# A change to a kernel

A Trainium2 kernel in raw Bass. Each change is traced through the code before it is run; then its result is given, and at the end why.

## The inputs

From the reference program:

~~~python
D_MODEL = 1024
BATCH = 1
SEQ = 256
DEPTH = 4
N_MIXERS = 3
N_MLA = (DEPTH + 2) // 3
N_MOBA = (DEPTH + 1) // 3
N_SSD = DEPTH // 3
NORM_EPS = 1e-6
NEG_INF = -1e30
MAX_POS_OFFSET = 4096
MLA_HEADS = 16
MLA_Q_RANK = 256
MLA_KV_RANK = 256
MLA_NOPE = 128
MLA_ROPE = 64
MLA_V = 128
ROPE_BASE = 10000.0
ATTN_QBLOCK = 128
MOBA_HEADS = 8
MOBA_HEAD_DIM = D_MODEL // MOBA_HEADS
MOBA_BLOCK = 256
MOBA_TOPK = 3
MOBA_QCHUNK = 16
REL_BUCKETS = 32
REL_MAX_DIST = 128
SSD_INNER = 2 * D_MODEL
SSD_HEAD_DIM = 64
SSD_HEADS = SSD_INNER // SSD_HEAD_DIM
SSD_GROUPS = 2
SSD_HEADS_PER_GROUP = SSD_HEADS // SSD_GROUPS
SSD_STATE = 128
SSD_CONV = 4
SSD_CONV_DIM = SSD_INNER + 2 * SSD_GROUPS * SSD_STATE
SSD_IN_DIM = SSD_INNER + SSD_CONV_DIM + SSD_HEADS
SSD_CHUNK = 128
MLP_HIDDEN = 4 * D_MODEL
kernel_name = 'hybrid_mla_moba_ssd_trunk'
~~~

The reference program's inputs, by name, type and shape:

~~~text
x: float32 [1, 256, 1024]
positions: int32 [1, 256]
norm_mix: float32 [4, 1024]
norm_mlp: float32 [4, 1024]
norm_final: float32 [1024]
rel_bias: float32 [32, 8]
mla_w_in: float32 [2, 1024, 576]
mla_q_norm: float32 [2, 256]
mla_w_uq: float32 [2, 256, 3072]
mla_kv_norm: float32 [2, 256]
mla_w_ukv: float32 [2, 256, 4096]
mla_w_o: float32 [2, 2048, 1024]
moba_w_qkv: float32 [1, 1024, 3072]
moba_w_o: float32 [1, 1024, 1024]
ssd_w_in: float32 [1, 1024, 4640]
ssd_conv_w: float32 [1, 4, 2560]
ssd_conv_b: float32 [1, 2560]
ssd_dt_bias: float32 [1, 32]
ssd_a_log: float32 [1, 32]
ssd_d: float32 [1, 32]
ssd_norm: float32 [1, 2048]
ssd_w_out: float32 [1, 2048, 1024]
mlp_w1: float32 [4, 1024, 4096]
mlp_w2: float32 [4, 4096, 1024]
~~~

## The kernel

This version passes the check below. Parts that the changes do not touch are left out, as marked.

~~~python
import math
from contextlib import ExitStack
import numpy as np
import concourse.bass as bass
from concourse import mybir
F32 = mybir.dt.float32
F32R = mybir.dt.float32r
I32 = mybir.dt.int32
ALU = mybir.AluOpType
ACT = mybir.ActivationFunctionType
AX = mybir.AxisListType
P = 128
SEQ = 256
T = SEQ // P
DM = 1024
KD = DM // P
DEPTH = 4
EPS = 1e-6
NEG = -1e30
HID = 4 * DM
CH = 256
NCH = HID // CH
# ... lines 23 to 28 stand in the diff
MOBA_H, MOBA_D = 8, 128
MOBA_SCALE = MOBA_D ** -0.5
BUCKETS, MAX_DIST = 32, 128
# ... lines 32 to 34 left out
ZT = SSD_IN // P
# ... lines 36 to 40 left out
def shape_constants():
# ... lines 42 to 51 left out
        half = BUCKETS // 2
# ... lines 53 to 55 left out
    upper = (i[None, :] >= i[:, None]).astype(np.float32)
    return {"c_ident": np.eye(P, dtype=np.float32), "c_mask": mask, "c_invfreq": inv.astype(np.float32)[None, :],
            "c_onehot": onehot, "c_upper": upper}
class Jobs:
    def __init__(self, bank_ready, bank_free):
        self.bank_ready, self.bank_free = bank_ready, bank_free
        self.at = {}
# ... lines 63 to 65 left out
    def add(self, key, bank=None, ready=None, freed=None):
        b = (self.last + 1) % 4 if bank is None else bank
        self.last = b
        if ready is None:
            self.n_ready[b] += 1
            ready = (self.bank_ready[b], self.n_ready[b])
        if freed is None:
            self.n_free[b] += 1
            freed = (self.bank_free[b], self.n_free[b])
        assert key not in self.at, key
        self.at[key] = (b, ready, freed, self.prev_freed[b])
        self.prev_freed[b] = freed
def build(nc, A, out, stages):
    ctx = ExitStack()
    with ctx:
        def sb(name, shape, dt=F32, c=ctx):
            return c.enter_context(nc.sbuf_tensor(name, shape, dt))
        def sem(name):
            return ctx.enter_context(nc.semaphore(name))
        kinds = [s[0] for s in stages]
        NN = len(stages) + 1
        raw = sb("raw", [P, SLOTS, UNIT])
        whi = sb("whi", [P, SLOTS, UNIT], F32R)
        wlo = sb("wlo", [P, SLOTS, UNIT], F32R)
        x = sb("x", [P, T, DM])
        xn = sb("xn", [P, T, DM])
        gbc = sb("gbc", [P, DM])
        hhi = sb("hhi", [P, KD, SEQ], F32R)
        hlo = sb("hlo", [P, KD, SEQ], F32R)
# ... lines 95 to 102 stand in the diff
        bank = [ctx.enter_context(nc.psum_tensor(f"bank{b}", [P, 512], F32)) for b in range(4)]
        raw_loaded = [sem(f"raw_loaded{s}") for s in range(SLOTS)]
        w_hi_done = [sem(f"w_hi_done{s}") for s in range(SLOTS)]
        w_split = [sem(f"w_split{s}") for s in range(SLOTS)]
        w_used = [sem(f"w_used{s}") for s in range(SLOTS)]
        bank_ready = [sem(f"bank_ready{b}") for b in range(4)]
        bank_free = [sem(f"bank_free{b}") for b in range(4)]
        ident_loaded = sem("ident_loaded")
        mask_loaded = sem("mask_loaded")
        x_loaded = [sem(f"x_loaded{t}") for t in range(T)]
        x_ready = sem("x_ready")
        gain_loaded = sem("gain_loaded")
        ssq_done = sem("ssq_done")
        ms_done = sem("ms_done")
        rstd_done = sem("rstd_done")
        xn_done = sem("xn_done")
        pool_const = sem("pool_const")
        h_hi_done = sem("h_hi_done")
        acc_done = sem("acc_done")
        relu_done = sem("relu_done")
        usq_done = sem("usq_done")
# ... lines 124 to 129 stand in the diff
        c_ssq = sb("c_ssq", [P, 2, T, 2])
        c_ms = sb("c_ms", [P, 2, T, 2])
        c_rstd = sb("c_rstd", [P, 2, T, 2])
# ... lines 133 to 135 left out
        rinv = sb("rinv", [P, 2, 2])
        crows = sb("crows", [P, P])
        drow = sb("drow", [ZT, 2])
# ... lines 139 to 144 stand in the diff
        g_ms = sb("g_ms", [P, SSD_G, T])
        g_rstd = sb("g_rstd", [P, SSD_G, T])
        kp = sb("kp", [P, T, 4, ROPE])
# ... lines 148 to 181 left out
        with ExitStack() as stage:
            xsT = sb("xsT", [P, ZT, SEQ], F32, stage)
            BT = sb("BT", [P, SSD_G, SEQ], F32, stage)
            CT = sb("CT", [P, SSD_G, SEQ], F32, stage)
# ... lines 186 to 198 left out
        if "ssd" in kinds:
            (ssd_loaded, upper_loaded, acs_stored, dt_abs, dt_exp, dt_u, dt_ln, dt_out, da_done, acs_done, dec_io,
             drows_done, conv_done, silu_done, dec_diff, dec_exp, dec_ready, dx_done, g_done, gsq_done, gadd_done,
             ghi_done, glo_done, gms_done, grstd_done, ssd_half, tokv_done) = (sem(n) for n in (
# ... lines 203 to 205 left out
            dec_loaded = [sem(f"dec_loaded{b}") for b in range(4)]
        at_sems = {L: {n: sem(f"{n}_{L}") for n in ("scores_masked", "exp_done", "probs_normed", "o_hi_done")}
                   for kind, L, i in stages if kind in ("mla", "moba")}
        mla_sems = {L: {n: sem(f"{n}_{L}") for n in
                        ("c_ssq_done", "c_ms_done", "c_rstd_done", "cn_done", "c_hi_done", "kp_done", "q_roped")}
                    for kind, L, i in stages if kind == "mla"}
        rope_loaded = sem("rope_loaded")
        qkvg_loaded = sem("qkvg_loaded")
        ang_done = sem("ang_done")
        sin_done = sem("sin_done")
        bias_dram = nc.dram_tensor("bias_rows", (MOBA_H, P, 384), F32, kind="Internal").ap()
        rel_loaded = sem("rel_loaded")
        brow_stored = sem("brow_stored")
        bias_loaded = sem("bias_loaded")
        units, first = [], {}
# ... lines 221 to 227 left out
        def used(key):
            return w_used[first[key] % SLOTS], first[key] // SLOTS + 1
        jobs = Jobs(bank_ready, bank_free)
# ... lines 231 to 257 left out
        def plan_mla_piece(L, i, g, q):
# ... lines 259 to 271 left out
            if q == 3:
                jobs.add(("v", L, g, 0))
                jobs.add(("v", L, g, 1), ready=used(("ukv", L, g)))
        def plan_mla(j, L, i):
            w_in = A["mla_w_in"][i]
            M = mla_sems[L]
            unit(("cq", L), KD, QR, cols(w_in, 0, QR))
# ... lines 279 to 286 stand in the diff
            if bias_in_mla and j == 0:
                jobs.add("bias")
            for q in range(4):
                plan_mla_piece(L, i, 0, q)
            plan_attn(L, MLA_H, lambda h: plan_mla_piece(L, i, h // 4 + 1, h % 4) if h < MLA_H - MLA_GRP else None,
                      A["mla_w_o"][i])
# ... lines 293 to 342 left out
        for j, (kind, L, i) in enumerate(stages):
# ... lines 344 to 351 left out
            if kind == "ssd":
                plan_ssd(L)
        last_units = {}
        for j, (kind, L, i) in enumerate(stages):
            last_units[j] = {"mla": ("wo", L, MLA_H // 2 - 1), "moba": ("wo", L, MOBA_H // 2 - 1),
                             "mlp": ("down", L, NCH - 1), "ssd": ("so", L, 7)}[kind]
        raw_count, seen = [], [0] * SLOTS
        for n, (a, b, srcs) in enumerate(units):
            seen[n % SLOTS] += 16 * len(srcs)
            raw_count.append(seen[n % SLOTS])
        def hi_lo(key):
            a, b, _ = units[first[key]]
            s = first[key] % SLOTS
            return (whi[:, s, :a * b].rearrange("p (a b) -> p a b", a=a),
                    wlo[:, s, :a * b].rearrange("p (a b) -> p a b", a=a))
        def wait_unit(te, key):
            te.wait_ge(w_split[first[key] % SLOTS], first[key] // SLOTS + 1)
        def open_job(te, key):
            b, _, _, before = jobs.at[key]
            if before:
                te.wait_ge(*before)
            return bank[b]
        def job_ready(eng, key):
            eng.wait_ge(*jobs.at[key][1])
            return bank[jobs.at[key][0]]
        def ready(key):
# ... lines 378 to 380 left out
        def job_copied(eng, key):
            eng.wait_ge(*jobs.at[key][2])
        split_to = {"act": 0, "dve": 0}
        def act_splits(act, key, ahead=AHEAD):
            while split_to["act"] < min(first.get(key, key) + ahead + 1, len(units)):
                n = split_to["act"]
                s, k = n % SLOTS, n // SLOTS
                e = units[n][0] * units[n][1]
                act.wait_ge(raw_loaded[s], raw_count[n])
                if k:
                    act.wait_ge(w_used[s], k)
                nc.scalar.activation(whi[:, s, :e], raw[:, s, :e], ACT.Copy).then_inc(w_hi_done[s], 1)
                split_to["act"] += 1
        def dve_splits(dve, key, ahead=AHEAD):
            while split_to["dve"] < min(first.get(key, key) + ahead + 1, len(units)):
                n = split_to["dve"]
                s, k = n % SLOTS, n // SLOTS
                e = units[n][0] * units[n][1]
                dve.wait_ge(w_hi_done[s], k + 1)
                nc.vector.tensor_tensor(wlo[:, s, :e], raw[:, s, :e], whi[:, s, :e].bitcast(F32),
                                        ALU.subtract).then_inc(w_split[s], 1)
                split_to["dve"] += 1
        dve_count = [0]
        def link(dve, ins):
            dve_count[0] += 1
            ins.then_inc(dve_seq, 1)
            dve.wait_ge(dve_seq, dve_count[0])
        def pair(hi, lo, *index):
            return hi[index], lo[index]
        def mm3(ps, lhs, rhs, start, stop):
            nc.tensor.matmul(ps, lhs[0], rhs[0], start=start, stop=False)
            nc.tensor.matmul(ps, lhs[0], rhs[1], start=False, stop=False)
            return nc.tensor.matmul(ps, lhs[1], rhs[0], start=False, stop=stop)
        def tok(t):
            return slice(t * P, (t + 1) * P)
        def x_value(j, t):
            return (j - 1) * 2 * T + 2 * (t + 1)
        def wait_x(eng, j, t):
            if j == 0:
                eng.wait_ge(x_loaded[t], 16)
            else:
                eng.wait_ge(x_ready, x_value(j, t))
        def act_sumsq(act, j, t):
            wait_x(act, j, t)
            if j * T + t:
                act.wait_ge(ssq_done, j * T + t)
            nc.scalar.activation(junk[:], x[:, t, :], ACT.Square,
                                 accum_out=ssq[:, j * T + t:j * T + t + 1]).then_inc(ssq_done, 1)
        def act_tr(act, j, t):
            for half in range(2):
# ... lines 431 to 444 stand in the diff
        def dve_scale_half(dve, j, t, half):
            n = slice(512 * half, 512 * half + 512)
            if j:
                dve.wait_ge(x_ready, (j - 1) * 2 * T + 2 * t + half + 1)
            else:
                dve.wait_ge(x_loaded[t], 16)
# ... lines 451 to 470 stand in the diff
                nc.vector.tensor_tensor(hlo[:, 4 * half:4 * half + 4, tok(t)],
                                        bank[jobs.at["tr", j, t, half][0]][:].rearrange("p (k n) -> p k n", k=4),
# ... lines 473 to 487 stand in the diff
                dve_residual(dve, j - 1, 1, [1])
                dve_tr(dve, j, 1, [0])
                dve_scale_half(dve, j, 1, 1)
                dve_tr(dve, j, 1, [1])
            else:
                dve_residual(dve, j - 1, 1)
                if j < len(stages):
                    dve_tr(dve, j, 0)
                dve_scale_x(dve, j, 1)
                if j < len(stages):
                    dve_tr(dve, j, 1)
        def dve_square_rstd(dve, j):
            dve.wait_ge(ssq_done, (j + 1) * T)
# ... lines 501 to 506 stand in the diff
                pool.wait_ge(ms_done, norm_index[j] * T + t + 1)
                nc.gpsimd.tensor_tensor(rstd[:, c:c + 1], ms[:, c:c + 1], neghalf[:, 0:1], ALU.pow).then_inc(rstd_done, 1)
        def deferred(j):
            return j < len(stages) and stages[j][0] == "mlp"
        def pe_tr(te, j, t, halves=(0, 1)):
            for half in halves:
                te.wait_ge(xn_done, 2 * (j * T + t) + half + 1)
                ps = open_job(te, ("tr", j, t, half))
                for k in range(4):
                    kk = 4 * half + k
                    mm = nc.tensor.transpose(ps[:, k * P:(k + 1) * P], xn[:, t, kk * P:(kk + 1) * P], ident[:])
                mm.then_inc(ready(("tr", j, t, half)), 1)
        def tile_ready(te, j, t, halves=(0, 1)):
# ... lines 520 to 530 stand in the diff
            w = hi_lo(key)
            for m, ks in parts or [(m, range(KD)) for m in range((width + P - 1) // P)]:
                c = slice(m * P, min((m + 1) * P, width))
                for k in ks:
                    mm = mm3(ps[0:c.stop - c.start, m * SEQ:(m + 1) * SEQ],
                             (w[0][:, k, c], w[1][:, k, c]), (hhi[:, k, :], hlo[:, k, :]), k == 0, k == KD - 1)
            if (m + 1) * P >= width and KD - 1 in ks:
                mm.then_inc(used(key)[0], 1)
# ... lines 539 to 557 left out
        def pe_out(te, key, lhs, first_unit, last_unit, tiles=range(T)):
            wait_unit(te, key)
            wh, wl = hi_lo(key)
            for t in tiles:
# ... lines 562 to 575 left out
                if t == T - 1:
                    mm.then_inc(used(key)[0], 1)
# ... lines 578 to 585 left out
        def dve_residual(dve, j, t, halves=(0, 1)):
            for half in halves:
                if 2 * t + half < 3:
                    dve.wait_ge(acc_done, acc_rounds[j] + 1 + t)
                else:
                    dve.wait_ge(*used(last_units[j]))
                n = slice(512 * half, 512 * half + 512)
                if stages[j][0] == "ssd":
                    ins = nc.vector.scalar_tensor_tensor(out=x[:, t, n], in0=acc[t][half][:],
                                                         scalar=g_rstd[:, 1, t:t + 1], in1=x[:, t, n],
                                                         op0=ALU.mult, op1=ALU.add)
                elif stages[j][0] == "mlp":
                    ins = nc.vector.scalar_tensor_tensor(out=x[:, t, n], in0=acc[t][half][:],
                                                         scalar=rstd[:, j * T + t:j * T + t + 1], in1=x[:, t, n],
                                                         op0=ALU.mult, op1=ALU.add)
                else:
                    ins = nc.vector.tensor_tensor(x[:, t, n], acc[t][half][:], x[:, t, n], ALU.add)
                ins.then_inc(x_ready, 1)
        norm_index, n_full = {}, 0
# ... lines 605 to 609 left out
        for j, (kind, L, i) in enumerate(stages):
# ... lines 611 to 659 left out
        for kind, L, i in stages:
# ... lines 661 to 663 left out
        def pe_attn(te, j, L, heads, qk, qk_waits, v_of, v_waits, piece):
            R = at_sems[L]
# ... lines 666 to 671 left out
            for h in range(heads + 2):
                if h < heads:
# ... lines 674 to 676 left out
                    for t in range(T):
                        dst = ps[:, 0:P] if t == 0 else ps[:, P:3 * P]
# ... lines 679 to 707 left out
        def act_attn(act, L, heads, piece, ahead):
            R = at_sems[L]
            for h in range(heads + 3):
# ... lines 711 to 714 left out
                if h < heads:
                    s = h % 2
                    act.wait_ge(R["scores_masked"], h + 1)
                    nc.scalar.activation(P_sb[:, s, 0:P], S_sb[:, s, 0:P], ACT.Exp, bias=nmx[:, s, 0:1],
                                         accum_out=rsum[:, s, 0:1])
                    nc.scalar.activation(P_sb[:, s, P:3 * P], S_sb[:, s, P:3 * P], ACT.Exp, bias=nmx[:, s, 1:2],
                                         accum_out=rsum[:, s, 1:2]).then_inc(R["exp_done"], 1)
# ... lines 722 to 730 left out
        def dve_attn(dve, L, heads, scale, mask_of, piece, ahead):
            R = at_sems[L]
# ... lines 733 to 758 left out
        def pe_mla_piece(te, L, g, q):
            s = g % 2
            HW, KW = NOPE + ROPE, NOPE + VD
            if q == 0:
# ... lines 763 to 765 left out
                for t in range(T):
                    dst = ps[:, t * 256:(t + 1) * 256].rearrange("p (h d) -> p h d", h=MLA_GRP)
# ... lines 768 to 770 left out
                mm.then_inc(ready(("qpe", L, g)), 1)
            if q == 1:
                wh, wl = hi_lo(("uq", L, g))
                for pr in range(2):
# ... lines 775 to 780 left out
                    mm.then_inc(ready(("qn", L, g, pr)), 1)
            if q == 2:
# ... lines 783 to 788 left out
                mm.then_inc(ready(("qpT", L, g)), 1)
                wait_unit(te, ("ukv", L, g))
                wh, wl = hi_lo(("ukv", L, g))
                for pr in range(2):
# ... lines 793 to 798 left out
                    mm.then_inc(ready(("kn", L, g, pr)), 1)
            if q == 3:
                wh, wl = (w.rearrange("p k (h d) -> p k h d", h=MLA_GRP) for w in hi_lo(("ukv", L, g)))
                for t in range(T):
                    ps = open_job(te, ("v", L, g, t))
                    dst = ps[:].rearrange("p (h d) -> p h d", h=MLA_GRP)
# ... lines 805 to 807 left out
                    mm.then_inc(ready(("v", L, g, t)), 1)
        def act_mla_piece(act, L, g, q):
# ... lines 810 to 812 left out
            if q == 1:
                for pr in range(2):
                    ps = job_ready(act, ("qn", L, g, pr))
                    nc.scalar.activation(qT[:, s, 2 * pr:2 * pr + 2, :], ps[:].rearrange("p (h n) -> p h n", h=2),
                                         ACT.Copy).then_inc(freed(("qn", L, g, pr)), 1)
            if q == 2 and g == 0:
                act_splits(act, ("ukv", L, g))
            if q == 3:
                for t in range(T):
                    ps = job_ready(act, ("v", L, g, t))
                    nc.scalar.activation(v_sb[:, s, t, :], ps[:], ACT.Copy).then_inc(freed(("v", L, g, t)), 1)
        def dve_rope(dve, t, heads, src, src_freed, dst, done, dup):
# ... lines 825 to 838 left out
            nc.vector.tensor_tensor(dst, a, b, ALU.add).then_inc(done, 1)
# ... lines 840 to 856 left out
                    nc.vector.tensor_copy(kT[:, s, 2 * pr:2 * pr + 2, :],
                                          ps[:].rearrange("p (h n) -> p h n", h=2)).then_inc(freed(("kn", L, g, pr)), 1)
        def pe_mla(te, j, L):
# ... lines 860 to 885 stand in the diff
                for b in range(4):
                    mm = nc.tensor.transpose(ps[:, b * P:(b + 1) * P], cn[:, t, b * P:(b + 1) * P], ident[:])
                mm.then_inc(ready(("ct", L, t)), 1)
            te.wait_ge(M["kp_done"], T)
            ps = open_job(te, ("kpT", L))
# ... lines 891 to 895 left out
            mm.then_inc(ready(("kpT", L)), 1)
# ... lines 897 to 910 left out
                    lambda h: [("v", L, h // 4, 0), ("v", L, h // 4, 1)] if h % 4 == 0 else [],
                    lambda te, h: pe_mla_piece(te, L, h // 4 + 1, h % 4) if h < MLA_H - MLA_GRP else None)
        def act_mla(act, j, L, i):
# ... lines 914 to 919 stand in the diff
                    if t or n:
# ... lines 921 to 927 stand in the diff
                                     ACT.Copy).then_inc(M["c_hi_done"], 1)
            ps = job_ready(act, ("kpT", L))
            nc.scalar.activation(kpT[:].rearrange("p a n -> p (a n)"), ps[:], ACT.Copy).then_inc(freed(("kpT", L)), 1)
            for q in range(4):
                act_mla_piece(act, L, 0, q)
            act_attn(act, L, MLA_H, lambda act, h: act_mla_piece(act, L, h // 4 + 1, h % 4)
                     if h < MLA_H - MLA_GRP else None, lambda h: 2)
        def dve_mla(dve, j, L, i):
# ... lines 936 to 941 stand in the diff
                                        ALU.add).then_inc(M["c_ms_done"], 1)
            dve.wait_ge(qkvg_loaded, 64)
            for t in range(T):
                dve.wait_ge(M["c_rstd_done"], t + 1)
                for n in range(2):
                    c = slice(256 * n, 256 * (n + 1))
                    nc.vector.scalar_tensor_tensor(out=cn[:, t, c], in0=bank[jobs.at["c", L, t][0]][:, c],
                                                   scalar=c_rstd[:, i, t, n:n + 1], in1=qkvg[:, i, c], op0=ALU.mult,
                                                   op1=ALU.mult).then_inc(M["cn_done"], 1)
# ... lines 951 to 955 left out
            for t in range(T):
                dve.wait_ge(M["c_hi_done"], t + 1)
                nc.vector.tensor_tensor(clo[:, :, tok(t)], bank[jobs.at["ct", L, t][0]][:].rearrange("p (b n) -> p b n", b=4),
                                        chi[:, :, tok(t)].bitcast(F32), ALU.subtract).then_inc(freed(("ct", L, t)), 1)
# ... lines 960 to 968 left out
        def pool_mla(pool, L, i):
            M = mla_sems[L]
            for t in range(T):
# ... lines 972 to 984 stand in the diff
                mm.then_inc(used(key)[0], 1)
        def pe_moba_piece(te, L, h):
            if h >= 4 and h % 2 == 0:
                for t in range(T):
                    pe_moba_v(te, L, h, t)
# ... lines 990 to 992 left out
        def act_moba_piece(act, L, h):
            for p in {0: (0, 1), 4: (2,), 6: (3,)}.get(h, ()):
                key = ("mv", L, p)
                if p == 0:
                    act_splits(act, key)
                ps = job_ready(act, key)
                nc.scalar.activation(v_sb[:, p % 2, :, 0:256], ps[:].rearrange("p (t n) -> p t n", t=T),
                                     ACT.Copy).then_inc(freed(key), 1)
            key = ("mqk", L, h)
            ps = job_ready(act, key)
# ... lines 1003 to 1009 stand in the diff
                    lambda h, t: v_sb[:, (h // 2) % 2, t, (h % 2) * P:(h % 2 + 1) * P],
                    lambda h: [("mv", L, h // 2)],
# ... lines 1012 to 1023 left out
        def pe_bias(te):
# ... lines 1025 to 1027 left out
            nc.tensor.matmul(ps[0:MOBA_H, 0:384], relx[:], onehot[:], start=True, stop=True).then_inc(ready("bias"), 1)
# ... lines 1029 to 1034 left out
        def pool_bias_load(pool, j):
            pool.wait_ge(brow_stored, 16)
            wait_x(pool, j, T - 1)
            for dst, off, n in ((bias[:, :, P:3 * P], P - 1, 2 * P), (bias[:, :, 0:P], 2 * P - 1, P)):
                src = bass.AP(bias_dram.tensor, off, [[383, P], [P * 384, MOBA_H], [1, n]])
                pool.dma_start(dst, src).then_inc(bias_loaded, 16)
        DT, EXP, U, LN, DD, DEC, DTO, ACS = range(8)
        def pe_ssd(te, j, L):
# ... lines 1043 to 1050 left out
            nc.tensor.transpose(ps[:, P:P + ZT], drows[:].rearrange("p a b -> p (a b)"),
                                ident[0:ZT, 0:ZT]).then_inc(ready("scol"), 1)
            for n in range(10):
                if n:
                    proj(("cv", n))
                if n == 4:
# ... lines 1057 to 1063 left out
                    mm.then_inc(ready("tokv"), 1)
# ... lines 1065 to 1071 left out
                    mm.then_inc(ready("cb"), 1)
# ... lines 1073 to 1075 left out
                    mm.then_inc(ready("Btok"), 1)
            job_copied(te, "Btok")
            def ydiag(q, c):
# ... lines 1079 to 1084 left out
                mm.then_inc(ready(("yd", q, c)), 1)
            def sums(g):
# ... lines 1087 to 1092 left out
                mm.then_inc(ready(("ss", g)), 1)
            for q in range(5):
                if q < 4:
                    te.wait_ge(silu_done, 2 + 2 * q + 2)
                    for c in range(T):
# ... lines 1098 to 1100 left out
                        mm.then_inc(ready(("xT", q, c)), 1)
# ... lines 1102 to 1135 left out
        def act_ssd(act, j, L):
# ... lines 1137 to 1148 left out
            dst = [BT, CT] + [xsT[:, 2 * n:2 * n + 2, :] for n in range(ZT // 2)]
# ... lines 1150 to 1152 left out
            for n in range(10):
# ... lines 1154 to 1164 left out
                if n == 1:
                    act.wait_ge(acs_done, 1)
                    for i in range(2):
                        ins = nc.scalar.activation(v[:, DEC, tok(i)], v[:, ACS, tok(i)], ACT.Exp,
                                                   bias=v[:, ACS, P - 1:P] if i == 0 else 0.0,
                                                   scale=-1.0 if i == 0 else 1.0).then_inc(dec_io, 1)
# ... lines 1171 to 1188 left out
            def gate_hi(n):
                if n >= 2:
                    act.wait_ge(*used(("so", L, n - 2)))
                for i in range(2):
                    ins = nc.scalar.activation(ghi[:, n % 2, i, :], gy[:, n % 2, i, :], ACT.Copy,
                                               scale=scol[:, 100 + 2 * n + i:101 + 2 * n + i])
# ... lines 1195 to 1224 left out
        def dve_ssd(dve, j, L):
# ... lines 1226 to 1319 left out
            for q in range(5):
# ... lines 1321 to 1348 left out
                if q == 3:
                    dve.wait_ge(grstd_done, 1)
                    for t in range(T):
                        if t == 0:
                            dve.wait_ge(acc_done, acc_rounds[j] - 1)
                        else:
                            dve.wait_ge(*used(("so", L, 3)))
# ... lines 1356 to 1360 left out
                if q < 4:
# ... lines 1362 to 1366 left out
                    nc.vector.tensor_tensor(y_sb[:, 1, :].rearrange("p (h d) -> p h d", h=8),
                                            ps[:].rearrange("p (h d) -> p h d", h=8),
                                            tokv[:, 5, hs].unsqueeze(2).to_broadcast([P, 8, SSD_HD]),
                                            ALU.mult).then_inc(freed(("yo", q)), 1)
# ... lines 1371 to 1386 left out
        def pool_ssd(pool, j, L):
            def load(q):
                for c in range(T):
                    b = (2 * q + c) % 4
                    if q >= 2:
                        pool.wait_ge(*jobs.at["yd", q - 2, c][1])
# ... lines 1393 to 1399 left out
            for n in range(8):
# ... lines 1401 to 1405 left out
                else:
                    if g:
                        pool.wait_ge(*jobs.at["ss", 0][1])
# ... lines 1409 to 1411 left out
                if n == 7 or n == 3:
                    pool.wait_ge(*jobs.at["ss", g][2])
# ... lines 1414 to 1432 left out
        def act_angles(act):
            act.wait_ge(ang_done, 1)
            nc.scalar.activation(csn[:, :, 1, 0, :], ang[:, 2], ACT.Sin, scale=-1.0).then_inc(sin_done, 1)
# ... lines 1436 to 1438 left out
        block = ctx.enter_context(nc.Block())
        @block.sync
        def _(sp):
# ... lines 1442 to 1449 stand in the diff
                    kind, L, _ = stages[j]
                    src = A["norm_mlp" if kind == "mlp" else "norm_mix"][L:L + 1, :]
                sp.dma_start(gbc[:], src.to_broadcast([P, DM])).then_inc(gain_loaded, 16)
# ... lines 1453 to 1460 stand in the diff
                if n in stage_unit:
                    gains(stage_unit[n] + 1)
                if k:
                    sp.wait_ge(w_split[s], k)
                w = b // len(srcs)
                for i, src in enumerate(srcs):
# ... lines 1467 to 1475 stand in the diff
            pool.wait_ge(pool_const, 1)
            nc.gpsimd.memset(relx[BUCKETS:BUCKETS + 1, :], 1.0).then_inc(pool_const, 1)
            pool.wait_ge(pool_const, 2)
# ... lines 1479 to 1481 left out
            pool.wait_ge(pool_const, 4)
            pool.dma_start(pos_i[:], A["positions"].rearrange("o (t p) -> p (o t)", p=P),
                           allow_slow_non_contiguous=True).then_inc(rope_loaded, 16)
# ... lines 1485 to 1490 stand in the diff
                               A["mla_kv_norm"][i:i + 1, :].to_broadcast([P, KVR])).then_inc(qkvg_loaded, 16)
            pool.dma_start(relx[0:BUCKETS, :], A["rel_bias"]).then_inc(rel_loaded, 16)
            pool.dma_start(onehot[:], A["c_onehot"]).then_inc(rel_loaded, 16)
            if "ssd" in kinds:
                for n, (dst, src) in enumerate((
                        (crows[0:80, :], A["ssd_conv_w"][0].rearrange("k (t p) -> (k t) p", p=P)),
                        (crows[80:100, :], A["ssd_conv_b"][0].rearrange("(t p) -> t p", p=P)),
                        (crows[100:116, :], A["ssd_norm"][0].rearrange("(t p) -> t p", p=P)),
                        (drow[:], A["ssd_d"][0].rearrange("(t a) -> t a", a=2)),
# ... lines 1500 to 1505 stand in the diff
            for j in range(NN):
                if j and j in norm_index:
                    pool_norm(pool, j)
                if j < NN - 1 and stages[j][0] == "moba":
                    pool_bias_load(pool, j)
                if j < NN - 1 and stages[j][0] == "ssd":
# ... lines 1512 to 1517 left out
        def _(act):
            for j, (kind, L, i) in enumerate(stages):
# ... lines 1520 to 1522 left out
                if kind == "mlp":
                    act_mlp(act, j, L)
                if kind == "ssd":
                    act_ssd(act, j, L)
                if kind == "mla":
# ... lines 1528 to 1545 stand in the diff
                    dve_ssd(dve, j, L)
                if kind == "mla":
# ... lines 1548 to 1555 stand in the diff
            pe_tr(te, 0, 0)
            for j, (kind, L, i) in enumerate(stages):
                if kind == "mlp":
                    pe_mlp(te, j, L)
                if kind == "ssd":
# ... lines 1561 to 1581 left out
~~~

## The check

Each version is built for the chip and then run in the instruction-level simulator with its race detector on. The run must end, and the outputs must be finite and agree with the reference within bounds. A version can fail by a data race, a semaphore race, a deadlock, NaN or inf, wrong values, a read of memory that it has not written, or a refusal by the build. The simulator fills memory that was never written with NaN and refuses most reads of bytes that still belong to an earlier tile.

## Change 1, to the kernel above

~~~diff
--- before.py
+++ after.py
@@ -23,6 +23,7 @@
 SLOTS = 4
 UNIT = 2048
 AHEAD = 3
+FIRST = 2
 MLA_H, NOPE, ROPE, VD, QR, KVR = 16, 128, 64, 128, 256, 256
 MLA_GRP = 4
 MLA_SCALE = (NOPE + ROPE) ** -0.5
@@ -95,8 +96,8 @@
         ident = sb("ident", [P, P])
         mask = sb("mask", [P, 384])
         junk = sb("junk", [P, DM])
-        ssq = sb("ssq", [P, NN * T])
-        ms = sb("ms", [P, NN * T])
+        ssq = sb("ssq", [P, NN * T + 1])
+        ms = sb("ms", [P, NN * T + 1])
         rstd = sb("rstd", [P, NN * T])
         neghalf = sb("neghalf", [P, 4])
         acc = [[ctx.enter_context(nc.psum_tensor(f"acc{t}{h}", [P, 512], F32)) for h in range(2)] for t in range(T)]
@@ -124,6 +125,14 @@
         uhi_done = sem("uhi_done")
         ulo_done = sem("ulo_done")
         out_stored = sem("out_stored")
+        last_gained = sem("last_gained")
+        rows_scaled = sem("rows_scaled")
+        half_scaled = sem("half_scaled")
+        first_loaded = [sem(f"first_loaded{n}") for n in range(FIRST)]
+        first_hi_done = sem("first_hi_done")
+        first_split = sem("first_split")
+        gain_ones = sem("gain_ones")
+        gain_spread = sem("gain_spread")
         dve_seq = sem("dve_seq")
         csn = sb("csn", [P, T, 2, 2, ROPE // 2])
         qkvg = sb("qkvg", [P, 2, QR + KVR])
@@ -139,6 +148,7 @@
         drows = sb("drows", [ZT, 2, SSD_HD])
         scol = sb("scol", [P, P + ZT])
         upper = sb("upper", [P, P])
+        onesrow = upper[0:1, :]
         ones = sb("ones", [P, 1])
         headc = sb("headc", [SSD_H, 4])
         tokv = sb("tokv", [P, 6, SSD_H])
@@ -279,8 +289,8 @@
             unit(("ckv", L), KD, KVR, cols(w_in, QR, QR + KVR))
             unit(("kpe", L), KD, ROPE, cols(w_in, QR + KVR, QR + KVR + ROPE))
             jobs.add(("c", L, 0), freed=(M["cn_done"], 2))
+            jobs.add(("kpe", L), ready=used(("kpe", L)))
             jobs.add(("c", L, 1), ready=used(("ckv", L)), freed=(M["cn_done"], 4))
-            jobs.add(("kpe", L), ready=used(("kpe", L)))
             for t in range(T):
                 jobs.add(("ct", L, t))
             jobs.add(("kpT", L))
@@ -431,14 +441,54 @@
                 ps = job_ready(act, ("tr", j, t, half))
                 nc.scalar.activation(hhi[:, 4 * half:4 * half + 4, tok(t)],
                                      ps[:].rearrange("p (k n) -> p k n", k=4), ACT.Copy).then_inc(h_hi_done, 1)
+        def act_first_half(act, n, half):
+            act.wait_ge(raw_loaded[n] if half else first_loaded[n], 16)
+            e = units[n][0] * units[n][1] // 2
+            c = slice(half * e, half * e + e)
+            nc.scalar.activation(whi[:, n, c], raw[:, n, c],
+                                 ACT.Copy).then_inc(first_hi_done if half == 0 else w_hi_done[n], 1)
+        def dve_first_half(dve, n, half):
+            if half == 0:
+                dve.wait_ge(first_hi_done, n + 1)
+            else:
+                dve.wait_ge(w_hi_done[n], 1)
+            e = units[n][0] * units[n][1] // 2
+            c = slice(half * e, half * e + e)
+            nc.vector.tensor_tensor(wlo[:, n, c], raw[:, n, c], whi[:, n, c].bitcast(F32),
+                                    ALU.subtract).then_inc(first_split if half == 0 else w_split[n], 1)
+        def act_first_norm(act):
+            act_sumsq(act, 0, 0)
+            act_first_half(act, 0, 0)
+            act_tr(act, 0, 0)
+            act_first_half(act, 0, 1)
+            act_first_half(act, 1, 0)
+            act_sumsq(act, 0, 1)
+            act_first_half(act, 1, 1)
+            split_to["act"] = FIRST
+            act_splits(act, FIRST, 0)
+            act_tr(act, 0, 1)
+        def dve_first_norm(dve):
+            dve_mean_square(dve, 0, 0)
+            dve_scale_rows(dve, 0, 0)
+            dve_first_half(dve, 0, 0)
+            dve_tr(dve, 0, 0)
+            dve_first_half(dve, 0, 1)
+            dve_first_half(dve, 1, 0)
+            dve_mean_square(dve, 0, 1)
+            dve_first_half(dve, 1, 1)
+            dve_scale_rows(dve, 0, 1)
+            split_to["dve"] = FIRST
+            dve_splits(dve, FIRST, 0)
+            dve_tr(dve, 0, 1)
         def act_norm(act, j):
+            if j == 0:
+                act_first_norm(act)
+                return
             for t in range(T):
                 if not deferred(j):
                     act_sumsq(act, j, t)
                 if j < len(stages):
                     act_tr(act, j, t)
-                if j == t == 0:
-                    act_splits(act, 0, 1)
             if deferred(j):
                 for t in range(T):
                     act_sumsq(act, j, t)
@@ -451,20 +501,29 @@
             dve.wait_ge(gain_loaded, 16 * (j + 1))
             nc.vector.tensor_tensor(xn[:, t, n], x[:, t, n], gbc[:, n], ALU.mult).then_inc(xn_done, 1)
         def dve_scale_x(dve, j, t):
-            c = j * T + t
             if deferred(j):
                 dve_scale_half(dve, j, t, 0)
                 dve_scale_half(dve, j, t, 1)
                 return
-            dve.wait_ge(gain_loaded, 16 * (j + 1))
-            wait_x(dve, j, t)
+            dve_mean_square(dve, j, t)
+            dve_scale_rows(dve, j, t)
+        def dve_mean_square(dve, j, t):
+            c = j * T + t
             dve.wait_ge(ssq_done, c + 1)
             nc.vector.tensor_scalar(ms[:, c:c + 1], ssq[:, c:c + 1], 1.0 / DM, EPS, ALU.mult, ALU.add).then_inc(ms_done, 1)
+        def dve_scale_rows(dve, j, t):
+            c = j * T + t
+            wait_x(dve, j, t)
+            if j:
+                dve.wait_ge(gain_loaded, 16 * (j + 1))
             dve.wait_ge(rstd_done, norm_index[j] * T + t + 1)
             for half in range(2):
                 n = slice(512 * half, 512 * half + 512)
+                if j == 0:
+                    dve.wait_ge(gain_spread, half + 1)
                 nc.vector.scalar_tensor_tensor(out=xn[:, t, n], in0=x[:, t, n], scalar=rstd[:, c:c + 1],
-                                               in1=gbc[:, n], op0=ALU.mult, op1=ALU.mult).then_inc(xn_done, 1)
+                                               in1=gbc[:, n] if j else acc[1][half][:], op0=ALU.mult,
+                                               op1=ALU.mult).then_inc(xn_done, 1)
         def dve_tr(dve, j, t, halves=(0, 1)):
             for half in halves:
                 dve.wait_ge(h_hi_done, j * 4 + 2 * t + half + 1)
@@ -473,15 +532,12 @@
                                         hhi[:, 4 * half:4 * half + 4, tok(t)].bitcast(F32),
                                         ALU.subtract).then_inc(freed(("tr", j, t, half)), 1)
         def dve_norm(dve, j):
-            if j:
-                dve_residual(dve, j - 1, 0)
+            if j == 0:
+                dve_first_norm(dve)
+                return
+            dve_residual(dve, j - 1, 0)
             dve_scale_x(dve, j, 0)
-            if j == 0:
-                dve_tr(dve, j, 0)
-                dve_splits(dve, 0, 1)
-                dve_scale_x(dve, j, 1)
-                dve_tr(dve, j, 1)
-            elif deferred(j):
+            if deferred(j):
                 dve_tr(dve, j, 0)
                 dve_residual(dve, j - 1, 1, [0])
                 dve_scale_half(dve, j, 1, 0)
@@ -501,6 +557,53 @@
             link(dve, nc.vector.tensor_scalar(ms[:, j * T:j * T + T], ssq[:, j * T:j * T + T], 1.0 / DM, EPS,
                                               ALU.mult, ALU.add))
             link(dve, nc.vector.reciprocal(rstd[:, j * T:j * T + T], ms[:, j * T:j * T + T]))
+        def act_last_norm(act):
+            j = NN - 1
+            act_sumsq(act, j, 0)
+            def scale(t, half):
+                n = slice(512 * half, 512 * half + 512)
+                act.wait_ge(last_gained, 2 * t + half + 1)
+                act.wait_ge(rstd_done, norm_index[j] * T + t + 1)
+                nc.scalar.activation(xn[:, t, n], xn[:, t, n], ACT.Copy,
+                                     scale=rstd[:, j * T + t:j * T + t + 1]).then_inc(rows_scaled, 1)
+            scale(0, 0)
+            scale(0, 1)
+            for half in range(2):
+                act.wait_ge(x_ready, x_value(j, 0) + half + 1)
+                act.wait_ge(ssq_done, j * T + 1 + half)
+                n = slice(512 * half, 512 * half + 512)
+                c = j * T + 1 + half
+                nc.scalar.activation(junk[:, n], x[:, 1, n], ACT.Square,
+                                     accum_out=ssq[:, c:c + 1]).then_inc(ssq_done, 1)
+            scale(1, 0)
+        def dve_last_norm(dve):
+            j = NN - 1
+            c = j * T
+            def gain(t, half):
+                n = slice(512 * half, 512 * half + 512)
+                dve.wait_ge(x_ready, (j - 1) * 2 * T + 2 * t + half + 1)
+                nc.vector.tensor_tensor(xn[:, t, n], x[:, t, n], gbc[:, n], ALU.mult).then_inc(last_gained, 1)
+            dve_residual(dve, j - 1, 0)
+            dve.wait_ge(gain_loaded, 16 * NN)
+            gain(0, 0)
+            gain(0, 1)
+            dve_mean_square(dve, j, 0)
+            dve_residual(dve, j - 1, 1, [0])
+            gain(1, 0)
+            dve_residual(dve, j - 1, 1, [1])
+            dve.wait_ge(ssq_done, c + 2)
+            nc.vector.tensor_scalar(ms[:, c + 2:c + 3], ssq[:, c + 1:c + 2], 1.0 / DM, EPS, ALU.mult,
+                                    ALU.add).then_inc(dve_seq, 1)
+            dve_count[0] += 1
+            gain(1, 1)
+            dve.wait_ge(dve_seq, dve_count[0])
+            dve.wait_ge(ssq_done, c + 3)
+            nc.vector.scalar_tensor_tensor(out=ms[:, c + 1:c + 2], in0=ssq[:, c + 2:c + 3], scalar=1.0 / DM,
+                                           in1=ms[:, c + 2:c + 3], op0=ALU.mult, op1=ALU.add).then_inc(ms_done, 1)
+            dve.wait_ge(last_gained, 4)
+            dve.wait_ge(rstd_done, norm_index[j] * T + 2)
+            nc.vector.tensor_scalar(xn[:, 1, 512:DM], xn[:, 1, 512:DM], rstd[:, c + 1:c + 2], None,
+                                    ALU.mult).then_inc(half_scaled, 1)
         def pool_norm(pool, j):
             for t in range(T):
                 c = j * T + t
@@ -520,11 +623,9 @@
             for half in halves:
                 job_copied(te, ("tr", j, t, half))
         def pe_first_two(te, j, products):
-            tile_ready(te, j, 0)
             products(0, 0)
             pe_tr(te, j, 1)
             products(1, 0)
-            tile_ready(te, j, 1)
             products(0, 1)
             products(1, 1)
         def pe_channels(te, ps, key, width, parts=None):
@@ -860,26 +961,36 @@
             M = mla_sems[L]
             def compress(n, t):
                 key = (("cq", "ckv")[n], L)
-                if t == 0:
+                if t == 0 and first[key] >= FIRST:
                     wait_unit(te, key)
                 ps = open_job(te, ("c", L, t)) if n == 0 else bank[jobs.at["c", L, t][0]]
                 w = hi_lo(key)
                 for k in range(KD):
+                    if n == 0 and k % 4 == 0:
+                        tile_ready(te, j, t, [k // 4])
+                    if first[key] < FIRST and t == 0 and k % 4 == 0:
+                        te.wait_ge(*(first_split, n + 1) if k == 0 else (w_split[first[key]], 1))
                     mm = mm3(ps[:, n * 256:(n + 1) * 256], (hhi[:, k, tok(t)], hlo[:, k, tok(t)]),
                              (w[0][:, k, :], w[1][:, k, :]), k == 0, k == KD - 1)
                 if t == 1:
                     mm.then_inc(used(key)[0], 1)
                 elif n == 1:
                     mm.then_inc(ready(("c", L, 0)), 1)
-            pe_first_two(te, j, compress)
+            def rotary_key(t):
+                w = hi_lo(("kpe", L))
+                for k in range(KD):
+                    mm = mm3(bank[jobs.at["kpe", L][0]][:, t * ROPE:(t + 1) * ROPE],
+                             (hhi[:, k, tok(t)], hlo[:, k, tok(t)]), (w[0][:, k, :], w[1][:, k, :]), k == 0, k == KD - 1)
+                return mm
+            compress(0, 0)
+            compress(1, 0)
+            pe_tr(te, j, 1)
             wait_unit(te, ("kpe", L))
-            w = hi_lo(("kpe", L))
-            ps = open_job(te, ("kpe", L))
-            for t in range(T):
-                for k in range(KD):
-                    mm = mm3(ps[:, t * ROPE:(t + 1) * ROPE], (hhi[:, k, tok(t)], hlo[:, k, tok(t)]),
-                             (w[0][:, k, :], w[1][:, k, :]), k == 0, k == KD - 1)
-            mm.then_inc(used(("kpe", L))[0], 1)
+            open_job(te, ("kpe", L))
+            rotary_key(0)
+            compress(0, 1)
+            compress(1, 1)
+            rotary_key(1).then_inc(used(("kpe", L))[0], 1)
             for t in range(T):
                 te.wait_ge(M["cn_done"], 2 * (t + 1))
                 ps = open_job(te, ("ct", L, t))
@@ -914,6 +1025,7 @@
             M = mla_sems[L]
             act_splits(act, ("cq", L))
             act_splits(act, ("ckv", L))
+            act_splits(act, ("kpe", L))
             for t in range(T):
                 ps = job_ready(act, ("c", L, t))
                 for n in range(2):
@@ -921,7 +1033,6 @@
                         act.wait_ge(M["c_ssq_done"], 2 * t + n)
                     nc.scalar.activation(junk[:, 0:256], ps[:, 256 * n:256 * (n + 1)], ACT.Square,
                                          accum_out=c_ssq[:, i, t, n:n + 1]).then_inc(M["c_ssq_done"], 1)
-            act_splits(act, ("kpe", L))
             for t in range(T):
                 ps = job_ready(act, ("ct", L, t))
                 nc.scalar.activation(chi[:, :, tok(t)], ps[:].rearrange("p (b n) -> p b n", b=4),
@@ -936,6 +1047,7 @@
             M = mla_sems[L]
             dve_splits(dve, ("cq", L))
             dve_splits(dve, ("ckv", L))
+            dve_splits(dve, ("kpe", L), 0)
             for t in range(T):
                 dve.wait_ge(M["c_ssq_done"], 2 * (t + 1))
                 nc.vector.tensor_scalar(c_ms[:, i, t, :], c_ssq[:, i, t, :], 1.0 / QR, EPS, ALU.mult,
@@ -972,13 +1084,15 @@
                 pool.wait_ge(M["c_ms_done"], t + 1)
                 nc.gpsimd.tensor_tensor(c_rstd[:, i, t, :], c_ms[:, i, t, :], neghalf[:, 0:2],
                                         ALU.pow).then_inc(M["c_rstd_done"], 1)
-        def pe_moba_v(te, L, h, t):
+        def pe_moba_v(te, L, h, t, j=None):
             key = ("mv", L, h // 2)
             if t == 0:
                 wait_unit(te, key)
             ps = open_job(te, key) if t == 0 else bank[jobs.at[key][0]]
             w = hi_lo(key)
             for k in range(KD):
+                if j is not None and h == 0 and k % 4 == 0:
+                    tile_ready(te, j, t, [k // 4])
                 mm = mm3(ps[:, t * 256:(t + 1) * 256], (hhi[:, k, tok(t)], hlo[:, k, tok(t)]),
                          (w[0][:, k, :], w[1][:, k, :]), k == 0, k == KD - 1)
             if t == T - 1:
@@ -1003,7 +1117,7 @@
             nc.scalar.activation(qT[:, h % 2, 0, :], ps[:, 0:SEQ], ACT.Copy)
             nc.scalar.activation(kT[:, h % 2, 0, :], ps[:, SEQ:2 * SEQ], ACT.Copy).then_inc(freed(key), 1)
         def pe_moba(te, j, L):
-            pe_first_two(te, j, lambda n, t: pe_moba_v(te, L, 2 * n, t))
+            pe_first_two(te, j, lambda n, t: pe_moba_v(te, L, 2 * n, t, j))
             pe_moba_piece(te, L, 0)
             pe_attn(te, j, L, MOBA_H, lambda h: [(qT[:, h % 2, 0, :], kT[:, h % 2, 0, :])],
                     lambda h: [("mqk", L, h)],
@@ -1442,8 +1556,10 @@
             def gains(j):
                 if j >= NN:
                     return
-                if j:
-                    sp.wait_ge(xn_done, 2 * j * T)
+                if j == 0:
+                    sp.dma_start(gbc[0:1, :], A["norm_mix"][0:1, :]).then_inc(gain_loaded, 16)
+                    return
+                sp.wait_ge(xn_done, 2 * j * T)
                 if j == NN - 1:
                     src = A["norm_final"].unsqueeze(0)
                 else:
@@ -1453,8 +1569,14 @@
             sp.dma_start(x[:, 0, :], A["x"][0, tok(0), :]).then_inc(x_loaded[0], 16)
             gains(0)
             sp.dma_start(ident[:], A["c_ident"]).then_inc(ident_loaded, 16)
-            sp.dma_start(x[:, 1, :], A["x"][0, tok(1), :]).then_inc(x_loaded[1], 16)
             for n, (a, b, srcs) in enumerate(units):
+                if n == 1:
+                    sp.dma_start(x[:, 1, :], A["x"][0, tok(1), :]).then_inc(x_loaded[1], 16)
+                if n < FIRST:
+                    dst = raw[:, n, :a * b].rearrange("p (a b) -> p a b", a=a)
+                    sp.dma_start(dst[:, 0:a // 2, :], srcs[0][:, 0:a // 2, :]).then_inc(first_loaded[n], 16)
+                    sp.dma_start(dst[:, a // 2:a, :], srcs[0][:, a // 2:a, :]).then_inc(raw_loaded[n], 16)
+                    continue
                 s, k = n % SLOTS, n // SLOTS
                 if n == SLOTS:
                     sp.dma_start(mask[:], A["c_mask"]).then_inc(mask_loaded, 16)
@@ -1467,9 +1589,14 @@
                     dst = raw[:, s, :a * b].rearrange("p (a b) -> p a b", a=a)[:, :, i * w:(i + 1) * w]
                     sp.dma_start(dst, src).then_inc(raw_loaded[s], 16)
             for t in range(T):
-                sp.wait_ge(xn_done, 2 * ((NN - 1) * T + t + 1))
-                sp.dma_start(out[0, t * P:(t + 1) * P, :], xn[:, t, :]).then_inc(out_stored, 16)
-            sp.wait_ge(out_stored, 16 * T)
+                for half in range(2):
+                    if t and half:
+                        sp.wait_ge(half_scaled, 1)
+                    else:
+                        sp.wait_ge(rows_scaled, 2 * t + half + 1)
+                    n = slice(512 * half, 512 * half + 512)
+                    sp.dma_start(out[0, t * P:(t + 1) * P, n], xn[:, t, n]).then_inc(out_stored, 16)
+            sp.wait_ge(out_stored, 16 * 2 * T)
         @block.gpsimd
         def _(pool):
             nc.gpsimd.memset(neghalf[:], -0.5).then_inc(pool_const, 1)
@@ -1485,6 +1612,7 @@
             pool.dma_start(invf[:], A["c_invfreq"].to_broadcast([P, ROPE // 2])).then_inc(rope_loaded, 16)
             if 0 in norm_index:
                 pool_norm(pool, 0)
+            pool.wait_ge(raw_loaded[FIRST], raw_count[FIRST])
             for i in range(2):
                 pool.dma_start(qkvg[:, i, 0:QR], A["mla_q_norm"][i:i + 1, :].to_broadcast([P, QR])).then_inc(qkvg_loaded, 16)
                 pool.dma_start(qkvg[:, i, QR:QR + KVR],
@@ -1500,6 +1628,7 @@
                         (headc[:, 0:1], A["ssd_dt_bias"][0].unsqueeze(1)),
                         (headc[:, 1:2], A["ssd_a_log"][0].unsqueeze(1)))):
                     pool.dma_start(dst, src).then_inc(ssd_loaded, 16)
+                pool.wait_ge(gain_spread, 2)
                 pool.dma_start(upper[:], A["c_upper"]).then_inc(upper_loaded, 16)
             if "moba" in kinds and not bias_in_mla:
                 pool_bias_store(pool)
@@ -1528,18 +1657,16 @@
                     act_mla(act, j, L, i)
                 if kind == "moba":
                     act_moba(act, j, L)
-            act_norm(act, NN - 1)
+            act_last_norm(act)
         @block.vector
         def _(dve):
             if "moba" in kinds and not bias_in_mla:
                 dve_bias(dve)
-            for j in range(NN):
+            nc.vector.memset(onesrow, 1.0).then_inc(gain_ones, 1)
+            for j, (kind, L, i) in enumerate(stages):
                 dve_norm(dve, j)
                 if j == 0:
                     dve_angles(dve)
-                if j == NN - 1:
-                    break
-                kind, L, i = stages[j]
                 if kind == "mlp":
                     dve_mlp(dve, j, L)
                 if kind == "ssd":
@@ -1548,8 +1675,14 @@
                     dve_mla(dve, j, L, i)
                 if kind == "moba":
                     dve_moba(dve, j, L)
+            dve_last_norm(dve)
         @block.tensor
         def _(te):
+            te.wait_ge(gain_loaded, 16)
+            te.wait_ge(gain_ones, 1)
+            for half in range(2):
+                nc.tensor.matmul(acc[1][half][:], onesrow, gbc[0:1, 512 * half:512 * half + 512], start=True,
+                                 stop=True).then_inc(gain_spread, 1)
             te.wait_ge(ident_loaded, 16)
             if "moba" in kinds and not bias_in_mla:
                 pe_bias(te)
~~~

### Trace

1. Hunks in order.
 - Constants and tensors: `FIRST = 2`; `ssq` and `ms` gain one column; nine semaphores; `onesrow` is row 0 of `upper`.
 - Plan: job `kpe` is added between `("c",L,0)` and `("c",L,1)`.
 - First norm: units 0 and 1 are split in halves on ACT and DVE, in a hand-written order.
 - `dve_scale_x` becomes `dve_mean_square` plus `dve_scale_rows`. For j=0 the gain comes from `acc[1][half]`.
 - Last norm: gain and rstd scaling are separated; tile 1 uses two partial sums.
 - PE: `tile_ready` moves from `pe_first_two` into the products. MLA interleaves `rotary_key`.
 - ACT's `kpe` split moves earlier, and DVE gets an added `dve_splits(dve, ("kpe", L), 0)`. MOBA gets `j`.
 - SP: a one-row gain load, halved loads, halved stores.
 - Pool: waits on `raw_loaded[2]` and `gain_spread`.
 - PE prologue: two K=1 matmuls.

2. Gain broadcast. SP loads `gbc[0:1, :]` with `gain_loaded` 16. DVE memsets `onesrow`, giving `gain_ones` 1. PE waits for both and writes `acc[1][0]` and `acc[1][1]`: 512 fp32 each, one bank each, `start=True`. Both operands are fp32 on partition 0, and 1.0·g reproduces g on 128 rows. DVE waits `gain_spread >= half + 1`. It then reads one PSUM input and one SBUF input, which is legal. Rows 1 to 127 of `gbc` are not read for j=0 in the printed code.

3. Does a later writer hit these bytes too soon? `gains(1)` waits `xn_done >= 4`, which follows both spreads. `upper` is reloaded only after `pool.wait_ge(gain_spread, 2)`. PE reuses `acc[1]` only in output products, after `pe_tr(te,0,1)` has waited `xn_done` up to 4, and those increments belong to the DVE reads. Ordered.

4. Does the `continue` for n<2 drop a `gains` call? The map `stage_unit` is not printed. If the old code had issued `gains(1)` at n=0 or 1, SP would wait for `xn_done` 4 before loading unit 0 or 1, while DVE needed both in `dve_splits(dve, 0, 1)` before its second scaling. That would deadlock the passing version, so no such entry exists below n=2.

5. Halved units. Units cq and ckv are 8·256 = 2048 elements, so each half is 1024 elements, or k 0..3 and 4..7. `first_loaded[n]` reaches 16 for half 0 and `raw_loaded[n]` 16 for half 1; `raw_count` is 16 for one source. `first_hi_done` reaches 1 then 2, and so does `first_split`. `w_hi_done[n]` and `w_split[n]` get exactly one increment, so unit 4 still expects k+1 = 2 and SP waits `w_split[0] >= 1`. The second half comes behind the first on ACT and DVE, which are strict FIFO by the Trainium skill's engine pages. The later increment therefore covers both halves' reads of `raw`.

6. Start-up cycle? ACT: sumsq 0, half(0,0), tr(0,0), half(0,1), half(1,0), sumsq 1, half(1,1), unit 2, tr(0,1). DVE runs the matching order. PE: spreads, `pe_tr(0,0)`, then compress(0,0). At k=0 it waits for tile half 0 and `first_split` 1. At k=4 it waits for tile half 1 and `w_split[0]` 1. compress(1,0) needs `first_split` 2 and `w_split[1]` 1, both before ACT or DVE touch tr(0,1). Then `pe_tr(0,1)` needs `xn_done` 3 and 4, from `dve_scale_rows(0,1)`. Pool finishes `pool_norm(0)` before its new wait for unit 2. Even if `gains(1)` stands at n=2, `xn_done` 4 does not need unit 2. No cycle.

7. Banks after the job swap. The tr planning lines are not printed; taking the four tr jobs in banks r..r+3 just before plan_mla, c0 gets r, kpe r+1, c1 r+2, ct0 r+3, ct1 r, kpT r+1. PE opens kpe after tr(j,0,1) is freed and c1 after tr(j,1,0) is freed. In general, PE now opens kpe before c1, which agrees with the new plan order. `rotary_key(1)` starts a new group in kpe's bank, clearing bits only after `rotary_key(0)` has finished; its data remains, per the Trainium skill's PSUM page. Its columns 64..127 are disjoint.

8. PE waits. `compress(0,t)` waits both halves of tile t, and compress(1,t) follows it. `rotary_key(0)` reads tile 0 only; `rotary_key(1)` comes last. MOBA's h=0 does the same for both tiles, and `pe_moba_v` from `pe_moba_piece` has j None with h>=4. The bodies of `pe_mlp` and part of `pe_ssd` are left out; whether they call `pe_first_two` is not visible, and the printed calls are both adapted.

9. The earlier kpe split. ACT now reaches unit kpe+3, whose slot is ckv's, so it waits for compress(1,1). Does PE wait for ACT there? PE needs kpe's `w_split`. For j=0 DVE gave it in the first norm. For the second MLA with cq = N, the cq call reaches N+3, including kpe, needing only the previous stage's slots. Unit N+4 then needs compress(0,1), which by that time can run. DVE's `dve_splits(dve, ("kpe", L), 0)` adds nothing beyond ckv's lookahead, so it cannot block. The c1 statistics wait for the ckv-used value, reached afterwards. Closed.

10. Last norm, c = (NN-1)·T. ACT writes column c at `ssq_done` c+1, then c+1 and c+2. The highest column is NN·T, inside width NN·T+1. The half sums wait `x_ready` for each half and serialize on `junk`. DVE forms ms[c+2] = s1/DM + EPS, waits `dve_seq`, then ms[c+1] = s2/DM + ms[c+2]. That is the full mean plus EPS. `ms_done` rises twice, as `pool_norm` expects.

11. Could a gain write overtake a residual? Each `gain` waits for the matching `x_ready`. ACT scaling waits `last_gained` 1, 2, 3 and `rstd_done`; DVE scales the fourth piece after `last_gained` 4 and `rstd_done` of tile 1. ACT's scale(0,·) needs only mean_square(0), issued before DVE waits for ACT's half sums, so nothing circles.

12. Stores wait `rows_scaled` 1, 2, 3 and `half_scaled` 1. Four stores make 64, matching `16 * 2 * T`. No printed wait needs the final `xn_done` increments that are gone.

13. Other `dve_scale_x` users: the mean no longer waits on x or gain, but reads only `ssq`; the row scaling still has both waits. Printed and added semaphores come to roughly 120, below the 256 on the core, of which some are reserved. SBUF growth is two fp32 columns per partition.

14. No fault is found. The riskiest new access is the DVE read of `acc[1][half]` as the first gain, closed by `dve.wait_ge(gain_spread, half + 1)` before it and `xn_done` before reuse. Residual doubt lies in unprinted callers of `pe_first_two`. The forecast is a pass.

Verdict before the run: it passes the check (chance of passing: 85 in 100).

### Result

The version passed the check. It also gave the right result on a Trainium2 chip.

## Why change 1 passed

A near version failed with a semaphore race:

~~~text
SemaphoreRace: Activation (I-616) waits for semaphore $100 raw_loaded0 >= 16, which can be met by SP (I-55) (incremented it to 16) and also by SP (I-56) (incremented it to 32): on hardware the wait may pass after either.
~~~

From that version to this one:

~~~diff
--- before.py
+++ after.py
@@ -129,4 +129,5 @@
         rows_scaled = sem("rows_scaled")
         half_scaled = sem("half_scaled")
+        first_loaded = [sem(f"first_loaded{n}") for n in range(FIRST)]
         first_hi_done = sem("first_hi_done")
         first_split = sem("first_split")
@@ -367,5 +368,5 @@
         raw_count, seen = [], [0] * SLOTS
         for n, (a, b, srcs) in enumerate(units):
-            seen[n % SLOTS] += 16 * (2 if n < FIRST else len(srcs))
+            seen[n % SLOTS] += 16 * len(srcs)
             raw_count.append(seen[n % SLOTS])
         def hi_lo(key):
@@ -442,5 +443,5 @@
                                      ps[:].rearrange("p (k n) -> p k n", k=4), ACT.Copy).then_inc(h_hi_done, 1)
         def act_first_half(act, n, half):
-            act.wait_ge(raw_loaded[n], 16 * (half + 1))
+            act.wait_ge(raw_loaded[n] if half else first_loaded[n], 16)
             e = units[n][0] * units[n][1] // 2
             c = slice(half * e, half * e + e)
@@ -1574,6 +1575,6 @@
                 if n < FIRST:
                     dst = raw[:, n, :a * b].rearrange("p (a b) -> p a b", a=a)
-                    for h in (slice(0, a // 2), slice(a // 2, a)):
-                        sp.dma_start(dst[:, h, :], srcs[0][:, h, :]).then_inc(raw_loaded[n], 16)
+                    sp.dma_start(dst[:, 0:a // 2, :], srcs[0][:, 0:a // 2, :]).then_inc(first_loaded[n], 16)
+                    sp.dma_start(dst[:, a // 2:a, :], srcs[0][:, a // 2:a, :]).then_inc(raw_loaded[n], 16)
                     continue
                 s, k = n % SLOTS, n // SLOTS
~~~

The halved loads are the most fragile point. For units 0 and 1, SP issues two DMAs back to back, and ACT must know which half has landed. `.then_inc(first_loaded[n], 16)` marks k 0..3 and `.then_inc(raw_loaded[n], 16)` marks k 4..7. `act.wait_ge(raw_loaded[n] if half else first_loaded[n], 16)` therefore has one DMA behind each wait.

The near version put both increments on `raw_loaded[n]` and waited for `16 * (half + 1)`. Its message names that pair: Activation (I-616) waits for `raw_loaded0 >= 16`, which SP (I-55) or SP (I-56) can meet. The deciding rule is in the message. The Trainium skill's DMA page gives the chip's side: up to 16 engines finish independently, and two DMAs in flight on one semaphore can fill its count before the first has fully landed. ACT could then round half 0 from bytes not yet loaded.

The bookkeeping moves with it. `seen[n % SLOTS] += 16 * len(srcs)` counts 16 for a one-source unit, which matches the single remaining increment, so unit 4's threshold on slot 0 stays reachable. SP reloads that slot only after `w_split[0] >= 1`, which follows the half-1 wait.

The trace in hindsight. The forecast was right. Step 5 comes closest: it records 16 on each of `first_loaded[n]` and `raw_loaded[n]` and 16 in `raw_count`, but does not say why one shared semaphore would fail. Step 14 names the DVE read of `acc[1][half]`, guarded by `gain_spread`, as the riskiest access instead.

Step 11 is false in "ACT's scale(0,·) needs only mean_square(0)": it also waits for `last_gained` 1 and 2 and for `rstd_done` from Pool. DVE issues `gain(0, 0)` and `gain(0, 1)` before its wait for the half sums, so the absence of a cycle stands.

Steps 3, 4, 7 and 8 rest partly on left-out lines: the users of `acc`, `stage_unit`, the tr planning and other callers of `pe_first_two`. The pass settles these doubts for this build, and the chip gave the right result.

To carry over. When one load is cut into two DMAs so that the first part can be used early, check that each part has its own semaphore, or that the second part's increment is ordered after the first part's increment or after the wait for it, and that the expected totals count just the increments left on the old one.
